# A change to a kernel

A Trainium2 kernel in raw Bass. Each change is traced through the code before it is run; then its result is given, and at the end why.

## The inputs

From the reference program:

~~~python
D_MODEL = 2048
BATCH = 1
SEQ = 256
DEPTH = 1
HEAD_DIM = 128
ATTN_Q_HEADS = 8
ATTN_KV_HEADS = 2
ATTN_GROUP = ATTN_Q_HEADS // ATTN_KV_HEADS
WINDOW = 128
ATTN_BLOCK = 128
ROPE_THETA = 10000.0
RET_HEADS = 8
RET_QK_DIM = 128
RET_V_DIM = 256
RET_CHUNK = 128
PEER_HEADS = 8
PEER_N_KEYS = 128
PEER_N_EXPERTS = PEER_N_KEYS * PEER_N_KEYS
PEER_TOPK = 16
PEER_KEY_DIM = 256
PEER_HALF_DIM = PEER_KEY_DIM // 2
PEER_TOKEN_BLOCK = 128
NORM_EPS = 1e-6
ATTN_Q_W = ATTN_Q_HEADS * HEAD_DIM
ATTN_KV_W = ATTN_KV_HEADS * HEAD_DIM
RET_QK_W = RET_HEADS * RET_QK_DIM
RET_V_W = RET_HEADS * RET_V_DIM
IN_WIDTHS = (ATTN_Q_W, ATTN_KV_W, ATTN_KV_W, RET_QK_W, RET_QK_W, RET_V_W, RET_V_W, D_MODEL, D_MODEL)
IN_WIDTH = ATTN_Q_W + 2 * ATTN_KV_W + 2 * RET_QK_W + 2 * RET_V_W + 2 * D_MODEL
D_MIX = D_MODEL
ATT_HEADS = (D_MIX // 2) // HEAD_DIM
D_ATT = ATT_HEADS * HEAD_DIM
D_RNN = D_MIX - D_ATT
RNN_BLOCKS = 8
RNN_BLOCK = D_RNN // RNN_BLOCKS
CONV_WIDTH = 4
LRU_C = 8.0
def setup_inputs(seed=0):
    out = dict(first_inputs(seed))
    for name, value in second_inputs(seed + 1).items():
        if name != "x":
            out[name + "_2"] = value
    return out
def setup_inputs(seed=0):
    import zlib
    import numpy as np
    out = dict(_drawn_inputs(seed))
    spreads = {}
    factors = {'attn_sinks': 3.276,
     'mix_norm_2': 3.021,
     'b_forget_2': 3.424,
     'q_norm_2': 8.0,
     'k_norm_2': 4.865,
     'b_rec_gate_2': 21.521,
     'b_in_gate_2': 8.0,
     'ple_norm_2': 64.0,
     'ffn_norm_2': 6.499}
    for name, (base, spread) in spreads.items():
        noise = np.random.default_rng([zlib.crc32(name.encode()), seed]).standard_normal(out[name].shape)
        drawn = base * np.exp(spread * noise) if base else spread * noise
        out[name] = __import__('jax').numpy.asarray(drawn.astype(out[name].dtype))
    for name, factor in factors.items():
        out[name] = (out[name] * factor).astype(out[name].dtype)
    return out
~~~

## The kernel

This version passes the check below. Parts that the changes do not touch are left out, as marked.

~~~python
import concourse.bass as bass
from concourse import mybir
from contextlib import ExitStack
P = 128
D = 2048
T2 = 2
KC = D // P
CH = 512
SLOTS = 4
UNIT = 4096
HEADS = 8
HD = 128
EXPERTS = 32
DE = 256
CAP = 64
# ... lines 16 to 24 left out
GATE_A, GATE_R = P1W, P1W + D
Q2, K2, V2, RN2, P2W = 0, 1024, 2048, 3072, 4096
W2_F, W2_RX, W2_RG = 3072, 3080, 4104
DOWN_ROWS = 3
def order_of_units():
    order = [("in", u) for u in range(30)]
    gates = [[("gate", 0, n, which, half) for which in range(2) for half in range(2)] for n in range(4)]
# ... lines 32 to 42 stand in the diff
    return order + [("ple", j) for j in range(8)]
IN1 = [(QA, 1024), (KA, 512), (QR, 1024), (KR, 1024), (VR, 1024), (VR + 1024, 1024), (GR, 1024), (GR + 1024, 1024)]
SETS = 15
# ... lines 46 to 64 stand in the diff
        spare = [3] if 12 <= n < P else [4] if n >= P else []
        ring = [0, 1, 2] + spare
        b = min(ring, key=lambda b: seen.get(b, (-1, 0))[0])
        earlier, count = seen.get(b, (None, 0))
        rows.append((b, earlier, count + 1))
        seen[b] = (n, count + 1)
    return rows
UP_ROWS = rows_of_up()
# ... lines 73 to 80 left out
CHUNK_E = [("rx", 0), ("rx", 1), ("q", 0), ("q", 1), ("k", 0), ("k", 1), ("rg", 0), ("rg", 1),
           ("v", 0), ("v", 1)]
def steps_of_first_block():
    after = {3: [("rope", 0)], 4: [("x1",)], 5: [("rope", 1)], 6: [("tr", QA, QA, 1024)], 7: [("tr", KA, KA, 256)],
             9: [("S", 0), ("S", 1)], 11: [("T", 0), ("T", 1)], 12: [("V", 0), ("V", 1)], 13: [("rope", 2)],
             14: [("rope", 3)], 16: [("tr", QR, QR, 1024)], 18: [("tr", KR, KR, 1024)], 20: [("gains",)]}
# ... lines 87 to 89 left out
def steps_beside_picks():
    pe, act, dve = {}, {}, {}
# ... lines 92 to 103 stand in the diff
        put(pe, x + 3, "keys", 0, c)
        put(act, x + 4, "keys", 0, c)
# ... lines 106 to 114 stand in the diff
    put(dve, x + 2, "rope1", 0)
    put(pe, x + 3, "turn_in1", 0, QA, 6)
# ... lines 117 to 159 left out
        put(act, y + j // 2 * 2 + 1, "turn_ret", j)
    at = y + 4
# ... lines 162 to 171 stand in the diff
            elif name == "att":
                put(dve, x + 1, "weigh", c)
            elif name == "ret":
# ... lines 175 to 184 left out
            else:
                y = x + 2 * (c // 2)
                put(act, y + 1, "query", 1, c)
# ... lines 188 to 191 left out
        if name == "mix":
            put(dve, x + 4, "sum1", 1)
            put(act, x + 5, "root1", 1)
# ... lines 195 to 201 stand in the diff
        put(act, start - 2, "root2", t)
        if t == 1:
# ... lines 204 to 206 left out
            put(pe, start - 3, "route", 0, range(KC))
# ... lines 208 to 212 left out
        put(dve, start - 1, "rstd2", t)
        for i, key in enumerate([key for key in ORDER if key[:2] == ("in2", t)]):
# ... lines 215 to 223 stand in the diff
        put(dve, start + 1 + 3 * hop, "soft2", t)
        for c in range(6):
            put(act, x[c] + hop, "in2", t, c)
        for j in range(2):
            put(pe, x[j] + hop + 1, "turn_rx", t, j)
            put(act, x[j] + 2 * hop + 1, "turn_rx", t, j)
        y = x[1] + 3 * hop + 1
        put(dve, y, "conv", t)
        y += 2
        for g in range(2):
            put(pe, y + g * (1 + hop), "gates2", t, g)
            put(act, y + g * (1 + hop) + hop, "gates2", t, g)
        y += 1 + hop
        put(pe, y + hop + 1, "sums", t)
        put(act, y + 2 * hop + 1, "sums", t)
        put(dve, y + 2 * hop + 1, "sums", t)
        z = y + 2 * hop if t == 0 else start + 10
        put(act, z, "lru1", t)
        put(dve, z + hop, "lru1", t)
        put(act, z + 2 * hop, "lru2", t)
        put(dve, z + 3 * hop, "lru2", t)
        for w in range(2):
            y = x[3 + 2 * w]
            put(dve, y + 2 * hop, "qk1", t, w)
            put(act, y + 3 * hop, "qk", t, w)
            put(dve, y + 4 * hop, "qk2", t, w)
            put(pe, y + 4 * hop + 1, "turn_qk", t, w)
            put(act, y + 5 * hop + 1, "turn_qk", t, w)
        y += 5 * hop + 2
        for c in (6, 7):
            put(act, x[c] + hop, "in2", t, c)
        for j in range(2):
            r = max(y, x[6 + j] + hop + 1)
            put(pe, r, "turn_rg", t, j)
            put(dve, r + hop, "turn_rg", t, j)
        for c in (8, 9):
            put(act, max(x[c] + hop, r + 2 * hop), "in2", t, c)
# ... lines 261 to 273 left out
        else:
            a = max(y, r - 1, x[9] - 2)
            for g in range(2):
# ... lines 277 to 282 left out
                put(act, a + g + 1, "T", n)
# ... lines 284 to 290 stand in the diff
                put(pe, y + 1, "turn3", 1, c)
                put(dve, y, "turn3", 1, c)
                put(pe, y + 2, "route", 1, range(4 * c, 4 * c + 4))
        put(dve, y + 3 * hop, "sum3", t)
        put(act, y + 4 * hop, "root3", t)
        put(dve, y + 5 * hop, "rstd3", t)
    ticks = max(pe) + 1
    return pe, act, dve, fifth, ticks
def two_blocks(nc, A, consts, out):
# ... lines 300 to 305 left out
    with ctx:
# ... lines 307 to 310 left out
        H = sb("H", [P, T2, D])
        XT = sb("XT", [P, T2, D])
        XS = sb("XS", [P, T2, D])
        W = sb("W", [P, SLOTS, UNIT])
# ... lines 315 to 318 left out
        WR = sb("WR", [P, KC, 36])
        WF = sb("WF", [P, KC, 8])
# ... lines 321 to 323 left out
        GP = sb("GP", [P, KC])
# ... lines 325 to 337 left out
        P1 = big[:, 0:2 * P1W].rearrange("p (t n) -> p t n", t=2)
        KDEC = big[:, 15360:16384].rearrange("p (h d) -> p h d", h=8)
        IN = big[:, 18432:18688].rearrange("p (b c) -> p b c", b=2)
        STATE = P1[:, 1, GR:GR + D].rearrange("p (h e) -> p h e", h=8)
# ... lines 342 to 360 left out
        P2 = big[:, 0:12288].rearrange("p (t n) -> p t n", t=2)[:, :, 0:P2W]
# ... lines 362 to 379 left out
        XTE = XS[:, :, :].rearrange("p b (k s) -> p b k s", k=KC)
# ... lines 381 to 438 left out
        bank = [ctx.enter_context(nc.psum_tensor(f"bank{i}", [P, CH], f32)) for i in range(8)]
        w_loaded = [sem(f"w_loaded{s}") for s in range(SLOTS)]
        w_used = sem("w_used")
# ... lines 442 to 462 left out
        mixed, turned1, kept1, sums_ready, root_ready, inverted = (
            sem(n) for n in ("mixed", "turned1", "kept1", "sums_ready", "root_ready", "inverted"))
# ... lines 465 to 497 left out
        gu_loaded = [sem(f"gu_loaded{s}") for s in range(SLOTS)]
# ... lines 499 to 501 left out
        ple_loaded, up_done, out_ready, out_stored = (
# ... lines 503 to 509 stand in the diff
            return D if key[1] == 1 and key[0] in WIDE else 1024 if key[0] in ("in2", "out2") and key[1] == 0 else CH
# ... lines 511 to 517 stand in the diff
            return W[:, half_slot(half, e), :].rearrange("p (g n) -> p g n", g=2)
        def packed(k):
# ... lines 520 to 522 left out
        def down_row(n):
            b = n % DOWN_ROWS
            return W[:, 2 + b // 2, (b % 2) * D:(b % 2 + 1) * D]
        def up_row(n):
            b = UP_ROWS[n][0]
            return (W[:, 3, D:2 * D], XS[:, 0, :], XS[:, 1, :], XT[:, 0, :], XT[:, 1, :])[b]
# ... lines 529 to 544 left out
        def query_out(t, c):
            return bank[4 + (c if t else c % 2)]
# ... lines 547 to 560 left out
        def att(n):
            if n < 2:
                return P1, QA, KA, VA, SM1[:, n, :, :], PT1[:, n:n + 1, :]
            return (P1, QA, KA, VA, SMQ, PTQ) if n < 4 else (P2, Q2, K2, V2, SM, PT)
        @block.sync
        def _(sp):
            w_in, w_ab, w_rb, w_out = A["w_in"][0], A["w_attn_branch"][0], A["w_ret_branch"][0], A["w_out"][0]
            w_q, w2, w_out2, w_pg = A["w_peer_query"][0], A["w_in_2"][0], A["w_out_2"][0], A["w_ple_gate_2"][0]
            col = {"q": Q2, "k": K2, "v": V2, "rx": W2_RX, "rg": W2_RG}
            def rows(w, half, c):
                return w.rearrange("(k p) n -> p k n", p=P)[:, 8 * half:8 * half + 8, ds(c, CH)]
            wide_from = {"gate_a": w_in[:, GATE_A:GATE_A + D], "gate_r": w_in[:, GATE_R:GATE_R + D], "att": w_ab,
                         "ret": w_rb, "mix": w_out, "query": w_q}
# ... lines 574 to 590 stand in the diff
                    return rows(w_in, key[4], (GATE_R if key[3] else GATE_A) + CH * key[2])
                if kind == "att":
                    return rows(w_ab, 0, CH * key[2])
                if kind == "ret":
# ... lines 595 to 602 stand in the diff
                if kind == "out2":
                    return rows(w_out2, key[3], CH * key[2])
                return rows(w_pg, key[1] % 2, CH * (key[1] // 2))
            def load(i):
                if EARLIER[i] is not None:
                    sp.wait_ge(w_used, EARLIER[i] + 1)
                sp.dma_start(slot(i, columns(ORDER[i])), source(ORDER[i])).then_inc(w_loaded[SLOT[i]], 16)
# ... lines 610 to 624 left out
            for i in range(9, INDEX["mix", 0, 0, 0]):
                load(i)
            sp.wait_ge(ret_kept, HEADS)
# ... lines 628 to 643 stand in the diff
            for i in range(INDEX["in2", 1, 1, 0], UG):
                load(i)
# ... lines 646 to 649 left out
            def load_half(half, e, expert):
                to = half_of(half, e)
                loaded = gu_loaded[half_slot(half, e)]
                run = slice(half * D, (half + 1) * D)
# ... lines 654 to 657 left out
            for half in range(2):
                for e in range(2):
                    sp.wait_ge(w_used, UG - 3 + 2 * half + e)
# ... lines 661 to 687 left out
            for j in range(8):
                if j < SLOTS:
                    sp.wait_ge(gu_loaded[SLOT[UG + j]], n_rounds * (32 * PAIRS) + 32)
# ... lines 691 to 697 left out
        def _(pool):
            pool.wait_ge(w_used, 2)
# ... lines 700 to 712 left out
            pool.wait_ge(w_used, 8)
# ... lines 714 to 718 left out
            pool.wait_ge(w_used, INDEX["query", 0, 1, 0])
            pool.wait_ge(merged, 4)
            pool.wait_ge(keys_turned, 2)
            for n in range(PICKS):
# ... lines 723 to 728 left out
                pool.indirect_dma_start(down_row(n), None, down_t, row).then_inc(down_in[n % DOWN_ROWS], 16)
                b, earlier, _ = UP_ROWS[n]
# ... lines 731 to 737 stand in the diff
            n_rounds = pool.value_load(rounds[0:1, 0:1], min_val=1, max_val=MAX_ROUNDS)
# ... lines 739 to 757 left out
        def _(pe):
            turns = 0
            def xt(k, t):
                return XT[:, t, k * P:(k + 1) * P]
            def turn_raw():
                for k in range(KC):
# ... lines 764 to 770 left out
            def unit_in(u):
# ... lines 772 to 774 left out
                pe.wait_ge(w_loaded[SLOT[u]], LANDED[u])
                for k in range(8):
                    if q == 0 and k % 4 == 0:
                        pe.wait_ge(xt_act if k else xt_dve, half + 1)
                    mm = pe.matmul(bank[q % 4][:, :], xt(8 * half + k, 0), slot(u)[:, k, :],
                                   start=half == 0 and k == 0, stop=half == 1 and k == 7)
                mm.then_inc(w_used, 1)
# ... lines 782 to 789 stand in the diff
                    last = pe.transpose(out[:, b * P:(b + 1) * P], src[:, b * P:(b + 1) * P], ident)
                return last
            def gate_unit(n, which, half):
# ... lines 793 to 797 left out
                unit(("gate", 0, n, which, half), gate_out(gi)[:, :], lambda k: xt(8 * half + k, 0), half == 0, half == 1)
            def att_unit(n):
# ... lines 800 to 805 left out
                unit(("att", 0, n), bank[branch_bank(n)][:, :], lambda k: P1[:, 0, QA + k * P:QA + (k + 1) * P], True, True)
            def ret_unit(n, half):
                unit(("ret", 0, n, half), bank[branch_bank(n) + 1][:, :],
# ... lines 809 to 812 left out
            def bank_free(name, c):
# ... lines 814 to 818 left out
                elif name in ("gate_r", "att"):
                    pe.wait_ge(gate_kept, 8 + 4 * (name == "att") + c + 1)
                elif name == "ret":
                    pe.wait_ge(weighed, c + 1)
                elif name == "mix":
                    pe.wait_ge(merged_kept, 4 + c + 1)
# ... lines 825 to 845 stand in the diff
                if half == 0 and c < 2:
# ... lines 847 to 851 left out
                unit(("mix", 0, c, half), mix_out(0, c)[:, :],
                     lambda k: P1[:, 0, GR + (8 * half + k) * P:GR + (8 * half + k + 1) * P], half == 0, half == 1)
            def turn1(t, c):
                pe.wait_ge(mixed, 4 * t + c + 1)
                if t == 0 and c >= 2:
                    pe.wait_ge(kept1, c - 1)
                elif t == 0:
# ... lines 859 to 873 stand in the diff
                    pe.wait_ge(qt_kept, c)
                elif t == 0:
                    pe.wait_ge(kept1, 4)
# ... lines 877 to 887 left out
            def route(t, ks):
                for k in ks:
                    mm = pe.matmul(bank[4 if t == 0 else 6][:, 0:36], xt(k, t), WR[:, k, :], start=k == 0, stop=k == KC - 1)
                if ks[-1] == KC - 1:
                    mm.then_inc(routed, 1)
            def turn(src, n):
# ... lines 894 to 899 left out
                for c in range(0, n, CH):
# ... lines 901 to 905 left out
                    last.then_inc(turned, 1)
# ... lines 907 to 913 stand in the diff
                    if j == 0 and g == 0:
# ... lines 915 to 917 left out
                    for k in range(ks):
                        mm = pe.matmul(bank[4 + c][:, :], xt(ks * j + k, 1), slot(i, width)[:, k, c * CH:(c + 1) * CH],
                                       start=j == 0 and k == 0, stop=ks * j + k == KC - 1)
                mm.then_inc(w_used, 1)
# ... lines 922 to 969 left out
            def scores(n):
                nonlocal scored_so_far
                buf, cq, ck, _, _, _ = att(n)
# ... lines 973 to 1003 left out
            def turn_probs(n):
                _, _, _, _, sm, _ = att(n)
# ... lines 1006 to 1013 left out
            def values(n):
                buf, _, _, cv, _, pt = att(n)
# ... lines 1016 to 1112 left out
            turn(GR, D)
# ... lines 1114 to 1130 left out
            for c in range(1, 4):
                mix_unit(c, 0)
                turn1(0, c - 1)
# ... lines 1134 to 1141 stand in the diff
                pe.wait_ge(x2_ready, t + 1)
                if t == 1:
                    pe.wait_ge(out2_added, 4)
                    pe.wait_ge(attn_kept, 6)
                turn_four(bank[c], H[:, t, c * CH:(c + 1) * CH]).then_inc(turned2, 1)
            def paired_unit(key, lhs, first, last):
# ... lines 1148 to 1165 stand in the diff
                        pe.wait_ge(out2_added, 2)
# ... lines 1167 to 1175 stand in the diff
                elif c >= 2 and half == 0:
                    pe.wait_ge(in2_kept, 10 + c - 1)
                unit(("in2", 1, c, half), bank[c % 2][:, :], lambda k: xt(8 * half + k, 1), half == 0, half == 1)
            def out2_unit(c, half):
# ... lines 1180 to 1187 left out
                at = RN2 if half else Q2
                unit(("out2", 1, c, half), out2_out(1, c)[:, :], lambda k: P2[:, 1, at + k * P:at + (k + 1) * P],
                     half == 1, half == 0)
            def forget_gate(t):
                pe.wait_ge(kept2, 4 * t + 4)
                for k in range(KC):
                    mm = pe.matmul(bank[2][:, 0:8], xt(k, t), WF[:, k, :], start=k == 0, stop=k == KC - 1)
                mm.then_inc(fl_done, 1)
            def turn_rx(t, j):
# ... lines 1197 to 1199 left out
                at = RN2 + j * CH
                turn_four(bank[3 - j], P2[:, t, at:at + CH]).then_inc(rx_turned, 1)
# ... lines 1202 to 1220 left out
            def turn_qk(t, w):
# ... lines 1222 to 1224 left out
                for j in range(2):
# ... lines 1226 to 1228 left out
                    turn_four(bank[2 + j], P2[:, t, at:at + CH]).then_inc(qk_turned, 1)
            def turn_rg(t, j):
                pe.wait_ge(in2_kept, 10 * t + 7 + j)
                pe.wait_ge(qk_kept, 4 * t + 3 + j)
                at = RN2 + j * CH
                turn_four(bank[2 + j], P2[:, t, at:at + CH]).then_inc(rg_turned, 1)
# ... lines 1235 to 1244 left out
            for n in range(TICKS):
                if n < PICKS:
                    if n == P:
                        pe.wait_ge(s_kept, 8)
                    b, _, count = UP_ROWS[n]
                    pe.wait_ge(up_in[b], 16 * count)
# ... lines 1251 to 1255 left out
                for kind, *what in BESIDE_PE.get(n, ()):
                    if kind in WIDE and what[0] == 1:
# ... lines 1258 to 1272 left out
                    elif kind == "query":
                        query_unit(*what[1:])
# ... lines 1275 to 1282 left out
                    elif kind == "out2":
# ... lines 1284 to 1304 left out
                    elif kind == "route":
                        t, ks = what
                        pe.wait_ge(kept3, 4 * t + ks[-1] // 4 + 1)
                        if t == 1 and ks[0] == 0:
                            pe.wait_ge(probs_kept, 8)
                        route(t, ks)
# ... lines 1311 to 1323 left out
            for k in range(KC):
# ... lines 1325 to 1340 left out
            with pe.Fori(0, n_rounds) as r:
                with pe.Fori(0, PAIRS // 2) as i:
                    for p in range(2):
# ... lines 1344 to 1346 left out
                        for half in range(2):
                            for e in range(2):
                                pe.wait_ge(gu_loaded[half_slot(half, e)], r * (32 * PAIRS) + i * 64 + 32 * (p + 1))
                            for k in range(8):
                                for e in range(2):
                                    lo, hi = e * CAP, (e + 1) * CAP
                                    mm = pe.matmul(bank[2][lo:hi, :], XTE[:, p, 8 * half + k, lo:hi], moving(half, e, k),
# ... lines 1354 to 1368 left out
                        for n in range(4):
                            for f in range(2):
                                for e in range(2):
                                    lo, hi = e * CAP, (e + 1) * CAP
                                    mm = pe.matmul(bank[4 + n][lo:hi, :], HIDT[:, p, f, lo:hi], WD[:, e, f, n * CH:(n + 1) * CH],
# ... lines 1374 to 1387 left out
            for n in range(4):
# ... lines 1389 to 1397 left out
                for j in range(2):
                    u = UG + 2 * n + j
                    pe.wait_ge(w_loaded[SLOT[u]], LANDED[u])
                    for t in range(T2):
                        for k in range(8):
                            if n == 0 and t == 0:
                                pe.wait_ge(xt_dve if k % 2 else xt_act, 4 + (8 * j + k) // 2 + 1)
                            mm = pe.matmul(bank[2 * (n % 2) + t][:, :], xt(8 * j + k, t), slot(u)[:, k, :],
                                           start=j == 0 and k == 0, stop=j == 1 and k == 7)
                    mm.then_inc(w_used, 1)
        @block.scalar
        def _(act):
            def root_mean_square(ready, value, done):
# ... lines 1411 to 1414 left out
                act.activation(rms, ss, ACT.Sqrt, scale=1.0 / D, bias=eps).then_inc(done, 1)
            def keep_norm(which):
                for k in range(0, KC, 2):
# ... lines 1418 to 1427 left out
            def first_root(t):
                act.activation(XS[:, 1, :], H[:, t, :], ACT.Square, accum_out=ss[:, t:t + 1])
                act.drain()
                act.activation(rms[:, t:t + 1], ss[:, t:t + 1], ACT.Sqrt, scale=1.0 / D, bias=eps).then_inc(rms_ready, 1)
# ... lines 1432 to 1435 left out
            def root(ready, value, t, done):
                act.wait_ge(ready, value)
                act.activation(rms[:, t:t + 1], ss[:, t:t + 1], ACT.Sqrt, scale=1.0 / D, bias=eps).then_inc(done, 1)
            def square_tile(ready, t, done):
                act.wait_ge(ready, t + 1)
                act.drain()
                act.activation(P2[:, t, 0:D], H[:, t, :], ACT.Square, accum_out=ss[:, t:t + 1])
                act.drain()
                act.activation(rms[:, t:t + 1], ss[:, t:t + 1], ACT.Sqrt, scale=1.0 / D, bias=eps).then_inc(done, 1)
# ... lines 1445 to 1452 left out
            def keep_in1_turned(m, dst, b):
                act.wait_ge(turned, TURNS + m + 1)
                w = 256 if m == 2 else CH
# ... lines 1456 to 1462 stand in the diff
                    act.wait_ge(ret_out, HEADS + 4 * (g - 5))
                for c in range(width // CH):
# ... lines 1465 to 1471 left out
            def exps(n):
                _, _, _, _, sm, _ = att(n)
                _, _, nk = group(n)
# ... lines 1475 to 1482 left out
            def keep_probs(n):
                _, _, _, _, _, pt = att(n)
                _, _, nk = group(n)
# ... lines 1486 to 1498 left out
            def keep_scaled(t):
# ... lines 1500 to 1503 left out
                act.activation(XS[:, t, :].rearrange("p (k d) -> p k d", k=KC), H[:, t, :].rearrange("p (d k) -> p k d", k=KC),
                               ACT.Copy, scale=rstd[:, t:t + 1]).then_inc(xs_ready, 1)
            def keep_attended(n):
                buf, cq, _, _, _, _ = att(n)
                h0, t, _ = group(n)
# ... lines 1509 to 1516 left out
            for u in range(30):
                if u % 2:
                    c = u // 2
                    act.wait_ge(w_used, u + 1)
# ... lines 1521 to 1539 left out
            def keep_gate(n, which):
                act.wait_ge(w_used, INDEX["gate", 0, n, which, 1] + 1)
# ... lines 1542 to 1549 left out
            def keep_merged(t, n):
                act.wait_ge(merged_turned, 4 * t + n + 1)
                act.activation(P1[:, t, GR + n * CH:GR + (n + 1) * CH], bank[4 + n if t else branch_bank(n) + 1][:, :],
# ... lines 1553 to 1559 stand in the diff
                    act.wait_ge(query_turned, 4 * t + c - 1)
                act.activation(QN[:, c % 2, :], query_out(t, c)[:, :], ACT.Copy).then_inc(query_kept, 1)
# ... lines 1562 to 1571 left out
            def keep_keys(half):
                act.wait_ge(keys_turned, half + 1)
                if half == 0:
                    act.wait_ge(w_used, INDEX["ret", 0, 3, 1] + 1)
# ... lines 1576 to 1583 left out
            keep_turned(QR, D)
# ... lines 1585 to 1602 left out
            def gate_exps(g):
                act.wait_ge(best_ready, g + 1)
                gates = gate_all[:, g // 4, (g % 4) * BATCH:(g % 4 + 1) * BATCH]
# ... lines 1606 to 1612 stand in the diff
                if name == "v":
                    act.wait_ge(rnn_kept, 2 * t + 2)
                at = {"q": Q2, "k": K2, "v": V2, "rx": RN2, "rg": RN2}[name] + j * CH
                act.activation(P2[:, t, at:at + CH], bank[c % 2][:, :], ACT.Gelu_apprx_tanh if name == "rg" else ACT.Copy,
                               scale=rstd[:, t:t + 1]).then_inc(in2_kept, 1)
            gate_exps(0)
            for n in range(TICKS):
# ... lines 1620 to 1636 left out
                for kind, *what in BESIDE_ACT.get(n, ()):
# ... lines 1638 to 1657 left out
                    elif kind == "query":
# ... lines 1659 to 1706 left out
                    elif kind == "turn_qk":
                        t, w = what
                        for j in range(2):
                            at = w * 1024 + j * CH
                            act.wait_ge(qk_turned, 4 * t + 2 * w + j + 1)
                            act.activation(P2[:, t, at:at + CH], bank[2 + j][:, :], ACT.Copy).then_inc(qk_kept, 1)
# ... lines 1713 to 1732 left out
            for k in range(0, KC, 2):
# ... lines 1734 to 1752 left out
            for n in range(4):
                act.wait_ge(w_used, UG + 2 * n + 2)
# ... lines 1755 to 1760 left out
        def _(dve):
            TT, TS, STT = dve.tensor_tensor, dve.tensor_scalar, dve.scalar_tensor_tensor
            def scale_turned(which):
                for k in range(1, KC, 2):
# ... lines 1765 to 1779 left out
            def rope(t, at, heads):
# ... lines 1781 to 1783 left out
                spare = XSf[:, 0:1024] if t == 0 else P1[:, 1, VR + 1024:VR + D]
# ... lines 1785 to 1810 left out
            def prepare(n):
                _, _, _, _, sm, _ = att(n)
# ... lines 1813 to 1836 left out
            def normalize(n):
                _, _, _, _, sm, _ = att(n)
                _, _, nk = group(n)
# ... lines 1840 to 1869 left out
            def norm_ret():
# ... lines 1871 to 1880 left out
                TT(g, P1[:, 1, VR:VR + D], g, ALU.mult).then_inc(ret_ready, 1)
# ... lines 1882 to 1919 left out
            TT(P1[:, 0, GR:GR + D], P1[:, 0, VR:VR + D], P1[:, 0, GR:GR + D], ALU.mult).then_inc(ret_ready, 1)
            def merge(n):
                dve.wait_ge(w_used, INDEX["ret", 0, n, 1] + 1)
# ... lines 1923 to 1930 left out
            def weigh(c):
                dve.wait_ge(*wide_done("att", c))
# ... lines 1933 to 1935 left out
            def merge_wide(c):
                dve.wait_ge(*wide_done("ret", c))
# ... lines 1938 to 1942 left out
            def add_mix(t, c):
                if t == 0:
                    dve.wait_ge(w_used, INDEX["mix", 0, c, 1] + 1)
# ... lines 1946 to 1949 left out
            def keep1(t, c):
                dve.wait_ge(turned1, 4 * t + c + 1)
                scale_four(XT[:, t, c * CH:(c + 1) * CH], turn_out(t, c), 1, c).then_inc(kept1, 1)
# ... lines 1953 to 1968 left out
            def choose(g):
# ... lines 1970 to 1972 left out
                for half in range(2):
                    lo = 8 * half
                    for h, q in blocks:
                        dve.max(TV[:, h, q, lo:lo + 8], S[t][:, 2 * (h0 + h) + q, :])
                    yield
                    dve.drain()
                    for h, q in blocks:
                        dve.max_index(TIU[:, h, q, lo:lo + 8], TV[:, h, q, lo:lo + 8], S[t][:, 2 * (h0 + h) + q, :])
# ... lines 1981 to 1994 left out
                for half in range(2):
                    lo = 8 * half
                    for h in range(2):
                        dve.max(BV[:, h, lo:lo + 8], CAND[:, h, :])
                    yield
                    dve.drain()
                    for h in range(2):
                        dve.max_index(PU[:, 0, h, lo:lo + 8], BV[:, h, lo:lo + 8], CAND[:, h, :])
# ... lines 2003 to 2016 left out
                places = iota[:, 0:16].unsqueeze(1).unsqueeze(1).to_broadcast([P, 2, 16, 16])
                hot = HOT
                for q in range(2):
                    TT(hot, PF[:, q, :, :].unsqueeze(3).to_broadcast([P, 2, 16, 16]), places, ALU.is_equal)
# ... lines 2021 to 2133 left out
            def qk1(t, w):
                dve.wait_ge(in2_kept, 10 * t + 4 + 2 * w)
                x = P2[:, t, w * 1024:(w + 1) * 1024]
# ... lines 2137 to 2140 left out
            def qk2(t, w):
# ... lines 2142 to 2147 left out
                x = P2[:, t, w * 1024:(w + 1) * 1024].rearrange("p (h d) -> p h d", d=HD)
# ... lines 2149 to 2151 left out
            for _ in choose(0):
                pass
            coming = iter(())
            for n in range(TICKS):
# ... lines 2156 to 2169 left out
                for kind, *what in BESIDE_DVE.get(n, ()):
# ... lines 2171 to 2221 left out
                    elif kind == "turn_rg":
                        t, j = what
                        dve.wait_ge(rg_turned, 2 * t + j + 1)
                        TT(P2[:, t, RN2 + j * CH:RN2 + (j + 1) * CH].rearrange("p (b s) -> p b s", b=4),
# ... lines 2226 to 2228 left out
                        prepare(*what)
                    elif kind == "P":
# ... lines 2231 to 2237 stand in the diff
                        t, c = what
                        dve.wait_ge(turned3, 4 * t + c + 1)
# ... lines 2240 to 2339 left out
            for k in range(1, KC, 2):
# ... lines 2341 to 2424 left out
INPUTS = ["x", "attn_norm", "w_in", "attn_sinks", "w_attn_branch", "w_ret_branch", "w_out", "ffn_norm",
# ... lines 2426 to 2430 left out
def kernel(**inputs):
# ... lines 2432 to 2442 left out
    out = nc.dram_tensor("out", (1, 2 * P, D), mybir.dt.float32, kind="ExternalOutput").ap()
# ... lines 2444 to 2446 left out
~~~

## The check

Each version is built for the chip and then run in the instruction-level simulator with its race detector on. The run must end, and the outputs must be finite and agree with the reference within bounds. A version can fail by a data race, a semaphore race, a deadlock, NaN or inf, wrong values, a read of memory that it has not written, or a refusal by the build. The simulator fills memory that was never written with NaN and refuses most reads of bytes that still belong to an earlier tile.

## Change 1, to the kernel above

~~~diff
--- before.py
+++ after.py
@@ -32,11 +32,11 @@
     branch = [[("att", 0, n)] + [("ret", 0, n, half) for half in range(2)] for n in range(4)]
     order += gates[0] + gates[1] + branch[0] + gates[2] + branch[1] + gates[3] + branch[2] + branch[3]
     order += [("mix", 0, c, half) for c in range(4) for half in range(2)]
-    order += [("query", 0, c, half) for c in range(4) for half in range(2)]
-    order += [("in1", 1, g, j) for g in range(8) for j in range(2 if g == 1 else 4)]
+    order += [("query", 0, c, j) for c in range(4) for j in range(4 if c else 2)]
+    order += [("in1", 1, g, j) for g in range(8) for j in range(4 if g == 1 else 8)]
     for name in WIDE:
-        order += [(name, 1, j) for j in range(4 if name == "att" else 8)]
-    order += [("in2", 0, g, j) for g in range(5) for j in range(4)]
+        order += [(name, 1, j) for j in range(8 if name == "att" else 16)]
+    order += [("in2", 0, g, j) for g in range(5) for j in range(8)]
     order += OUT2[0]
     order += [("in2", 1, c, half) for c in range(10) for half in range(2)]
     order += OUT2[1]
@@ -46,19 +46,26 @@
 IN1_SETS = [SETS + sum(width // CH for _, width in IN1[:g]) for g in range(9)]
 TURNS = 11
 WIDE = ("gate_a", "gate_r", "att", "ret", "mix", "query")
-OUT2 = [[("out2", 0, g, j) for g in range(2) for j in (2, 3, 0, 1)],
+OUT2 = [[("out2", 0, g, j) for g in range(2) for j in (4, 5, 6, 7, 0, 1, 2, 3)],
         [("out2", 1, c, half) for half in (1, 0) for c in range(4)]]
 ORDER = order_of_units()
 INDEX = {key: i for i, key in enumerate(ORDER)}
-TWO_SLOTS, FOUR_AGAIN = INDEX["query", 0, 1, 0], INDEX["in2", 1, 0, 0]
+HALVES, WHOLE_AGAIN = INDEX["query", 0, 1, 0], INDEX["in2", 1, 0, 0]
 UG = INDEX["ple", 0]
-SLOT, LANDED, EARLIER = [], [], []
-for _i in range(len(ORDER)):
-    _slot = _i % SLOTS if _i < TWO_SLOTS else (_i - TWO_SLOTS) % 2 if _i < FOUR_AGAIN else (_i - FOUR_AGAIN) % SLOTS
-    _before = [j for j in range(_i) if SLOT[j] == _slot]
-    EARLIER.append(_before[-1] if _before else None)
-    SLOT.append(_slot)
-    LANDED.append(16 * (len(_before) + 1))
+def places_of_units():
+    places, landed, earlier, signals = [], [], [], [0] * SLOTS
+    for i in range(len(ORDER)):
+        half = HALVES <= i < WHOLE_AGAIN
+        s = (i - HALVES if half else i - WHOLE_AGAIN if i >= WHOLE_AGAIN else i) % SLOTS
+        lo, hi = (2048 * s, 2048 * (s + 1)) if half else (UNIT * s, UNIT * (s + 1))
+        there = [j for j in range(i) if places[j][0] == s or places[j][1] < hi and lo < places[j][2]]
+        signals[s] += 16
+        places.append((s, lo, hi))
+        landed.append(signals[s])
+        earlier.append(there[-1] if there else None)
+    return places, landed, earlier
+PLACES, LANDED, EARLIER = places_of_units()
+SLOT = [place[0] for place in PLACES]
 def rows_of_up():
     rows, seen = [], {}
     for n in range(PICKS):
@@ -92,12 +99,12 @@
     def put(table, tick, *step):
         table.setdefault(tick, []).append(step)
     when = {}
-    for i in range(4):
-        key = ("query", 0, 2 + i // 2, i % 2)
-        when[key] = int(i * 2.3)
+    for i in range(8):
+        key = ("query", 0, 2 + i // 4, i % 4)
+        when[key] = int(i * 1.15)
         put(pe, when[key], *key)
     for c in (2, 3):
-        x = when["query", 0, c, 1]
+        x = when["query", 0, c, 3]
         put(act, x + 1, "query", 0, c)
         put(pe, x + 2, "turn_query", 0, c)
         put(act, x + 3, "turn_query", 0, c)
@@ -106,9 +113,9 @@
     at = x + 4
     last = []
     for i, key in enumerate([key for key in ORDER if key[:2] == ("in1", 1)]):
-        when[key] = at + i if i < 6 else int(at + 6 + (i - 6) * 1.25)
+        when[key] = at + i // 2 if i < 12 else int(at + 6 + (i - 12) * 0.625)
         put(pe, when[key], *key)
-        if i + 1 in (4, 6, 10, 14, 18, 22, 26, 30):
+        if i + 1 in (8, 12, 20, 28, 36, 44, 52, 60):
             last.append(when[key])
     x = last[0]
     put(act, x + 1, "in1", 0)
@@ -162,10 +169,10 @@
     for name in WIDE:
         units = [key for key in ORDER if key[:2] == (name, 1)]
         for i, key in enumerate(units):
-            when[key] = int(at + i * 1.1)
+            when[key] = int(at + i * 0.55)
             put(pe, when[key], *key)
         x = when[units[-1]]
-        at = max(at + len(units) * 1.1, x + 2)
+        at = max(at + len(units) * 0.55, x + 2)
         for c in range(4):
             if name in ("gate_a", "gate_r"):
                 put(act, x + 1, "gate", 1, WIDE.index(name), c)
@@ -195,7 +202,7 @@
             put(dve, x + 6, "rstd1", 1)
     fifth = x + 5
     for t in range(T2):
-        start, pace, hop = (134, 4, 1) if t == 0 else (261, 1, 0)
+        start, pace, hop = (134, 2, 1) if t == 0 else (261, 1, 0)
         put(dve, start - 5, "sum", t)
         put(act, start - 4, "final", t)
         put(dve, start - 3, "final", t)
@@ -215,9 +222,9 @@
             when[key] = start + i * pace
             put(pe, start + i * pace, *key)
         for i, key in enumerate(OUT2[t]):
-            when[key] = start + (20 + i) * pace
+            when[key] = start + ((20 if t else 40) + i) * pace
             put(pe, when[key], *key)
-        x = {c: when["in2", 1, c, 1] if t else when["in2", 0, c // 2, 3] for c in range(10)}
+        x = {c: when["in2", 1, c, 1] if t else when["in2", 0, c // 2, 7] for c in range(10)}
         put(pe, start + 1, "forget", t)
         put(dve, start + 1 + hop, "soft1", t)
         put(act, start + 1 + 2 * hop, "soft", t)
@@ -284,7 +291,7 @@
                 put(pe, a + g + 2, "V", n)
                 put(act, a + g + 2, "V", n)
         for c in range(4):
-            y = when["out2", 1, c, 0] if t else when["out2", 0, c // 2, 1]
+            y = when["out2", 1, c, 0] if t else when["out2", 0, c // 2, 3]
             put(dve, y + hop, "out2", t, c)
             put(act, y + 2 * hop, "squares3", t, c)
             if t == 1:
@@ -503,7 +510,11 @@
             sem(n) for n in ("ple_loaded", "up_done", "out_ready", "out_stored"))
         block = ctx.enter_context(nc.Block())
         def slot(i, n=CH):
-            return W[:, SLOT[i], :].rearrange("p (k n) -> p k n", n=n)
+            _, lo, hi = PLACES[i]
+            return W[:, :, :].rearrange("p s n -> p (s n)")[:, lo:hi].rearrange("p (k n) -> p k n", n=n)
+        def depth(key):
+            _, lo, hi = PLACES[INDEX[key]]
+            return (hi - lo) // columns(key)
         def columns(key):
             if key[0] == "in1":
                 return IN1[key[2]][1]
@@ -511,7 +522,7 @@
         def wide_done(name, c):
             if c < 3:
                 return wide_chunk, 3 * WIDE.index(name) + c + 1
-            return w_used, INDEX[name, 1, 3 if name == "att" else 7] + 1
+            return w_used, INDEX[name, 1, 7 if name == "att" else 15] + 1
         def half_slot(half, e):
             return 2 * half + e
         def half_of(half, e):
@@ -574,17 +585,20 @@
             def source(key):
                 kind, t = key[0:2]
                 if kind == "in1":
-                    at, width = IN1[key[2]]
-                    ks = 4096 // width
-                    return w_in.rearrange("(k p) n -> p k n", p=P)[:, ks * key[3]:ks * key[3] + ks, at:at + width]
-                if t == 1 and kind in WIDE:
-                    return wide_from[kind].rearrange("(k p) n -> p k n", p=P)[:, 2 * key[2]:2 * key[2] + 2, :]
-                if t == 0 and kind == "in2":
-                    at = col[CHUNK_E[2 * key[2]][0]]
-                    return w2.rearrange("(k p) n -> p k n", p=P)[:, 4 * key[3]:4 * key[3] + 4, at:at + 1024]
-                if t == 0 and kind == "out2":
-                    at = 1024 * key[2]
-                    return w_out2.rearrange("(k p) n -> p k n", p=P)[:, 4 * key[3]:4 * key[3] + 4, at:at + 1024]
+                    w, at = w_in, IN1[key[2]][0]
+                elif t == 1 and kind in WIDE:
+                    w, at = wide_from[kind], 0
+                elif kind == "query":
+                    w, at = w_q, CH * key[2]
+                elif t == 0 and kind == "in2":
+                    w, at = w2, col[CHUNK_E[2 * key[2]][0]]
+                elif t == 0 and kind == "out2":
+                    w, at = w_out2, 1024 * key[2]
+                else:
+                    w, at = None, 0
+                if w is not None:
+                    n, ks = columns(key), depth(key)
+                    return w.rearrange("(k p) n -> p k n", p=P)[:, ks * key[-1]:ks * key[-1] + ks, at:at + n]
                 if kind == "in":
                     return rows(w_in, key[1] % 2, CH * (key[1] // 2))
                 if kind == "gate":
@@ -595,8 +609,6 @@
                     return rows(w_rb, key[3], CH * key[2])
                 if kind == "mix":
                     return rows(w_out, key[3], CH * key[2])
-                if kind == "query":
-                    return rows(w_q, key[3], CH * key[2])
                 if kind == "in2":
                     name, n = CHUNK_E[key[2]]
                     return rows(w2, key[3], col[name] + CH * n)
@@ -628,16 +640,16 @@
             sp.dma_start(HN[0], A["ffn_norm"].to_broadcast([P, D])).then_inc(grow_loaded, 16)
             for i in range(INDEX["mix", 0, 0, 0], INDEX["query", 1, 0]):
                 load(i)
-            sp.wait_ge(w_used, INDEX["ret", 1, 7] + 1)
+            sp.wait_ge(w_used, INDEX["ret", 1, 15] + 1)
             sp.dma_start(HN[1], A["ffn_norm"].to_broadcast([P, D])).then_inc(grow_loaded, 16)
-            for i in range(INDEX["query", 1, 0], INDEX["in2", 0, 0, 2]):
+            for i in range(INDEX["query", 1, 0], INDEX["in2", 0, 0, 4]):
                 load(i)
             sp.wait_ge(peer_scored, 8)
             sp.dma_start(WREC, A["w_rec_gate_2"][0].rearrange("b i j -> i b j")).then_inc(lru_loaded, 16)
             sp.dma_start(WING, A["w_in_gate_2"][0].rearrange("b i j -> i b j")).then_inc(lru_loaded, 16)
             sp.wait_ge(dotted, P)
             sp.dma_start(GROW, A["final_norm"].unsqueeze(0).to_broadcast([P, D])).then_inc(grow_loaded, 16)
-            for i in range(INDEX["in2", 0, 0, 2], INDEX["in2", 1, 1, 0]):
+            for i in range(INDEX["in2", 0, 0, 4], INDEX["in2", 1, 1, 0]):
                 load(i)
             sp.wait_ge(dotted, PICKS)
             sp.wait_ge(added, PICKS)
@@ -731,7 +743,7 @@
                 if earlier is not None:
                     pool.wait_ge(added, earlier + 1)
                 elif b >= 3:
-                    pool.wait_ge(w_used, INDEX[("query", 1, 7) if b == 4 else ("query", 0, 3, 1)] + 1)
+                    pool.wait_ge(w_used, INDEX[("query", 1, 15) if b == 4 else ("query", 0, 3, 3)] + 1)
                 pool.sem_inc(gathers, 1)
                 pool.indirect_dma_start(up_row(n), None, up_t, row).then_inc(up_in[b], 16)
             pool.wait_ge(rounds_ready, 1)
@@ -782,8 +794,9 @@
             def unit(key, out, lhs, first, last):
                 i = INDEX[key]
                 pe.wait_ge(w_loaded[SLOT[i]], LANDED[i])
-                for k in range(8):
-                    mm = pe.matmul(out, lhs(k), slot(i)[:, k, :], start=first and k == 0, stop=last and k == 7)
+                ks = depth(key)
+                for k in range(ks):
+                    mm = pe.matmul(out, lhs(k), slot(i)[:, k, :], start=first and k == 0, stop=last and k == ks - 1)
                 mm.then_inc(w_used, 1)
             def turn_four(out, src):
                 for b in range(4):
@@ -825,21 +838,19 @@
                 else:
                     pe.wait_ge(kept1, 4 + c + 1)
             def wide_unit(name, j):
-                i, count = INDEX[name, 1, j], 4 if name == "att" else 8
+                i, count = INDEX[name, 1, j], 8 if name == "att" else 16
                 first, last = j == 0, j == count - 1
                 at = {"att": QA, "ret": QR, "mix": GR}.get(name)
                 pe.wait_ge(w_loaded[SLOT[i]], LANDED[i])
                 if first and name in ("mix", "query"):
                     for c in range(3):
                         bank_free(name, c)
-                w = slot(i, D)
-                for c, k in [(c, k) for c in range(4) for k in range(2)] if first or last else [(c, k) for k in range(2) for c in range(4)]:
-                    if first and k == 0:
+                lhs = xt(j, 1) if at is None else P1[:, 1, at + j * P:at + (j + 1) * P]
+                for c in range(4):
+                    if first:
                         bank_free(name, c)
-                    b = 2 * j + k
-                    lhs = xt(b, 1) if at is None else P1[:, 1, at + b * P:at + (b + 1) * P]
-                    mm = pe.matmul(bank[4 + c][:, :], lhs, w[:, k, c * CH:(c + 1) * CH], start=first and k == 0, stop=last and k == 1)
-                    if last and k == 1 and c < 3:
+                    mm = pe.matmul(bank[4 + c][:, :], lhs, slot(i, D)[:, 0, c * CH:(c + 1) * CH], start=first, stop=last)
+                    if last and c < 3:
                         mm.then_inc(wide_chunk, 1)
                 mm.then_inc(w_used, 1)
             def mix_unit(c, half):
@@ -859,15 +870,16 @@
                     pe.wait_ge(merged, 4)
                     pe.wait_ge(merged_kept, 4)
                 turn_four(turn_out(t, c), H[:, t, c * CH:(c + 1) * CH]).then_inc(turned1, 1)
-            def query_unit(c, half):
-                if half == 0 and c >= 2:
+            def query_unit(c, j):
+                if j == 0 and c >= 2:
                     pe.wait_ge(query_kept, c - 1)
-                elif half == 0:
+                elif j == 0:
                     pe.wait_ge(mixed, 4)
                     pe.wait_ge(merged_kept, 4)
                 if c == 0:
-                    pe.wait_ge(kept1, 2 + 2 * half)
-                unit(("query", 0, c, half), query_out(0, c)[:, :], lambda k: xt(8 * half + k, 0), half == 0, half == 1)
+                    pe.wait_ge(kept1, 2 + 2 * j)
+                ks = 4 if c else 8
+                unit(("query", 0, c, j), query_out(0, c)[:, :], lambda k: xt(ks * j + k, 0), j == 0, ks * j + ks == KC)
             def turn_query(t, c):
                 pe.wait_ge(query_kept, 4 * t + c + 1)
                 if t == 0 and c:
@@ -907,7 +919,7 @@
                     turns += 1
             def in1_unit(g, j):
                 at, width = IN1[g]
-                ks = 4096 // width
+                ks = depth(("in1", 1, g, j))
                 i = INDEX["in1", 1, g, j]
                 pe.wait_ge(w_loaded[SLOT[i]], LANDED[i])
                 for c in range(width // CH):
@@ -1134,8 +1146,8 @@
                 mix_unit(c, 1)
             turn1(0, 3)
             for c in range(2):
-                query_unit(c, 0)
-                query_unit(c, 1)
+                for j in range(4 if c else 2):
+                    query_unit(c, j)
                 turn_query(0, c)
                 key_scores(0, c)
             def turn2(t, c):
@@ -1148,18 +1160,18 @@
                 i = INDEX[key]
                 pe.wait_ge(w_loaded[SLOT[i]], LANDED[i])
                 for c in range(2):
-                    for k in range(4):
+                    for k in range(2):
                         mm = pe.matmul(bank[c][:, :], lhs(k), slot(i, 1024)[:, k, c * CH:(c + 1) * CH],
-                                       start=first and k == 0, stop=last and k == 3)
+                                       start=first and k == 0, stop=last and k == 1)
                 mm.then_inc(w_used, 1)
             def in2_pair(g, j):
                 if g == 0:
                     pe.wait_ge(kept2, 4)
                 elif j == 0:
                     pe.wait_ge(in2_kept, 2 * g)
-                paired_unit(("in2", 0, g, j), lambda k: xt(4 * j + k, 0), j == 0, j == 3)
+                paired_unit(("in2", 0, g, j), lambda k: xt(2 * j + k, 0), j == 0, j == 7)
             def out2_pair(g, j):
-                if j == 2:
+                if j == 4:
                     if g == 0:
                         pe.wait_ge(in2_kept, 10)
                     else:
@@ -1167,9 +1179,8 @@
                     pe.wait_ge(rnn_kept, 2)
                 elif j == 0:
                     pe.wait_ge(attn_kept, 6)
-                at = RN2 if j >= 2 else Q2
-                paired_unit(("out2", 0, g, j), lambda k: P2[:, 0, at + (4 * (j % 2) + k) * P:at + (4 * (j % 2) + k + 1) * P],
-                            j == 2, j == 1)
+                at = (RN2 if j >= 4 else Q2) + 2 * (j % 4) * P
+                paired_unit(("out2", 0, g, j), lambda k: P2[:, 0, at + k * P:at + (k + 1) * P], j == 4, j == 3)
             def in2_unit(c, half):
                 if c == 0:
                     pe.wait_ge(kept2, 6 + 2 * half)
@@ -1456,7 +1467,7 @@
                 act.activation(P1[:, 1, dst:dst + w], bank[b][:, 0:w], ACT.Copy).then_inc(turn_kept, 1)
             def keep_in1(g):
                 at, width = IN1[g]
-                act.wait_ge(w_used, INDEX["in1", 1, g, 1 if g == 1 else 3] + 1)
+                act.wait_ge(w_used, INDEX["in1", 1, g, 3 if g == 1 else 7] + 1)
                 if g == 5:
                     act.wait_ge(roped, 8)
                 if g >= 6:
@@ -1553,7 +1564,7 @@
                                ACT.Copy).then_inc(merged_kept, 1)
             def keep_query(t, c):
                 if t == 0:
-                    act.wait_ge(w_used, INDEX["query", 0, c, 1] + 1)
+                    act.wait_ge(w_used, INDEX["query", 0, c, 3 if c else 1] + 1)
                 else:
                     act.wait_ge(*wide_done("query", c))
                 if 4 * t + c >= 2:
@@ -1606,7 +1617,7 @@
                 act.activation(gates, gates, ACT.Exp).then_inc(gate_exp, 1)
             def keep_in2(t, c):
                 name, j = CHUNK_E[c]
-                act.wait_ge(w_used, INDEX[("in2", 1, c, 1) if t else ("in2", 0, c // 2, 3)] + 1)
+                act.wait_ge(w_used, INDEX[("in2", 1, c, 1) if t else ("in2", 0, c // 2, 7)] + 1)
                 act.wait_ge(inverted, norm_count(2, t))
                 if name == "rg":
                     act.wait_ge(rx_turned, 2 * t + j + 1)
@@ -2231,7 +2242,7 @@
                         normalize(*what)
                     elif kind == "out2":
                         t, c = what
-                        dve.wait_ge(w_used, INDEX[("out2", 1, c, 0) if t else ("out2", 0, c // 2, 1)] + 1)
+                        dve.wait_ge(w_used, INDEX[("out2", 1, c, 0) if t else ("out2", 0, c // 2, 3)] + 1)
                         h = H[:, t, c * CH:(c + 1) * CH]
                         TT(h, out2_out(t, c)[:, :], h, ALU.add).then_inc(out2_added, 1)
                     elif kind == "turn3":
~~~

### Trace

**Step 1, the diff in order.**
- `order_of_units`: query(0,c) gets 4 units for c≥1. in1 gets 8 per group (4 for g=1), wide names 16 (att 8), in2(0,g) 8.
- Placement: `PLACES`, `LANDED`, `EARLIER` and `SLOT` are recomputed. Halves of 2048 elements are used between query(0,1,0) and in2(1,0,0), on `w_loaded[0..3]`.
- Ticks change for queries, in1, wide, in2 and out2.
- `slot`, `depth`, `wide_done` and `source` change.
- SP and Pool wait indices change.
- `unit`, `wide_unit`, `query_unit`, `in1_unit`, `paired_unit`, `in2_pair` and `out2_pair` change (banks 0,1 and 4..7).
- ACT and DVE `w_used` indices change.

**Step 2, bytes of W.** In the half phase s=0..3 gives flat 0..2048, 2048..4096, 4096..6144 and 6144..8192, which is exactly old slots 0 and 1. `down_row` uses `W[:, 2 + b // 2, ...]`, flat 8192..14336. `up_row(0)` is `W[:, 3, D:2*D]`, flat 14336..16384. There is no overlap. Whole units in slots 2 and 3 end before query(0,1,0), and Pool has `pool.wait_ge(w_used, INDEX["query", 0, 1, 0])`. The bytes are disjoint in time as well.

**Step 3, transition into halves: can a load overwrite a live unit?** query(0,1,1) has s=1 and range 2048..4096. It overlaps whole slot 0 and shares the semaphore of whole slot 1. `there` collects both kinds, and `there[-1]` is the larger index. `w_used` rises once per unit in PE program order and matmuls complete in order, so that wait covers both. query(0,1,2) covers 4096..6144: old slot 1's bytes with semaphore 2, the same argument. At the exit, in2(1,0,0) covers 0..4096 and waits for the latest of halves 0 and 1. in2(1,0,1) covers halves 2 and 3 and also semaphore 1.

**Step 4, can two DMAs share one `w_loaded[s]`?** The Trainium skill's DMA page warns that a shared semaphore may fill from a later DMA. Here the next load on s waits until the preceding user of s has incremented `w_used`, and that PE unit waited for its own `LANDED`. One DMA per semaphore is in flight. `LANDED` counts by `signals[s]`, the same semaphore `load` increments.

**Step 5, shapes.** query(0,0,j): 4096/512 = 8 deep, j=0,1. query(0,1,j): 2048/512 = 4, j=0..3, stop at 4·3+4=16. in1 width 1024: depth 2, 8 units; width 512: depth 4, 4 units. Wide: depth 1, 16 rows; att has 8 for 1024 rows. in2(0): depth 2, 8 units. `source` takes rows `ks*key[-1]`, and PE uses `xt(ks*j+k)`; they match. out2 order is 4,5,6,7,0..3: j=4 reads RN2+0, j=7 reads RN2+768, j=3 reads Q2+768. `first` is j==4 and `last` is j==3, and source rows 2j..2j+1 agree with the old concatenation.

**Step 6, `wide_unit`.** Each unit writes four banks once, with start only at j=0 and stop only at the last j. The last unit increments `wide_chunk` for c=0,1,2 and `w_used` at c=3: three per name, as `wide_done` expects with index 15 or 7. Each group keeps its own bank, so one start does not clear another group.

**Step 7, consumers.** `keep_query` waits for j=3 (c≥1) or j=1 (c=0). `keep_in1` waits for 7 or 3, `keep_in2` for 7. The DVE out2 step waits for `("out2", 0, c//2, 3)`, the last in order. All are final units. `query_unit(0, j)` waits for kept1 at 2 and 4, before chunks 0..7 and 8..15.

**Step 8, SP order.** `ret,1,15` is waited for after every mix load has been issued, so PE can reach it. The loads up to in2(0,0,3) precede `peer_scored` 8; `dotted, P` is followed by in2(0,0,4), whose predecessor runs at tick 134. The final 28 whole units put UG-4 on slot 0, so `UG - 3 + 2 * half + e` still names the right unit.

**Step 9, query ticks and Pool.** Ticks are 0,1,2,3,4,5,6,8, nondecreasing. Row b=3 is first used at n=12 and waits for query(0,3,3) at tick 8. That does not close a cycle. `at` becomes 12 instead of 10.

**Step 10, in1: could PE wait on ACT while ACT waits on a later PE step?** g=0 ends at at+3, and g=1 starts at at+4, the tick of ACT's keep; the old table had the same spacing. For g=6, i=51 gives at+30 and ACT is at at+31; in1(7,0), i=52, is also at at+31. Previously ACT was at at+31 as well. `keep_in1(6)` waits for `ret_out` at HEADS+4, and the PE steps giving it are left out. They depend on the VR groups, whose ends move from at+19 to at+20 and from at+24 to at+25. A cycle needs one of those heads at or after in1(7,0) in PE order. The printed lines do not show one.

**Step 11, wide end against tick 128.** From a start A, the old last query was near A+50. Now each 16-unit name spans about 10 ticks: gate_a ends at A+8 with the next at A+10, gate_r to A+20, att to A+25, ret to A+36, mix to A+47, query x near A+55. With the in1 delay of 3 the total slip is about 8, assuming the omitted line for A is a plain offset. Row b=4 is first used at n=128 and its gather needs query(1,15). in1 ends near 47, so for this wait alone A would need to exceed about 72 to cause deadlock. `fifth = x + 5` moves as well. The steps of `choose` after it are left out, so their margin to 128 is the least certain item.

**Step 12, second layer.** in2(0,g) ends at 134+16g+14, ACT keeps at +15, and the next group starts at +16: no cycle. The last group keeps at 213 and out2 starts at 214. `attn_kept` 6 is needed at (40+4)·2+134 = 222, as before, while attention moves 2 later. out2 ends at 228 and 244, well before 256.

**Step 13, weighing.** Data movement, counts and shapes close. The riskiest new access is the half load over two whole slots, closed by `there[-1]` with the in-order `w_used`. What remains is a schedule that slips by a few ticks, which could deadlock, and no printed line shows such a cycle. The forecast is a pass, with deadlock as the alternative.

Verdict before the run: it passes the check (chance of passing: 66 in 100).

### Result

The version passed the check. It also gave the right result on a Trainium2 chip.

## Why change 1 passed

A near version failed with a semaphore race:

~~~text
SemaphoreRace: SP (I-197) increments semaphore 101:w_loaded1 from 272 to 288 and is not ordered after PE (I-4536)'s wait for it >= 272, which can be met by SP (I-189) (incremented it to 272) and also by this update: on hardware the wait may pass after either.
~~~

From that version to this one:

~~~diff
--- before.py
+++ after.py
@@ -59,5 +59,5 @@
         s = (i - HALVES if half else i - WHOLE_AGAIN if i >= WHOLE_AGAIN else i) % SLOTS
         lo, hi = (2048 * s, 2048 * (s + 1)) if half else (UNIT * s, UNIT * (s + 1))
-        there = [j for j in range(i) if places[j][1] < hi and lo < places[j][2]]
+        there = [j for j in range(i) if places[j][0] == s or places[j][1] < hi and lo < places[j][2]]
         signals[s] += 16
         places.append((s, lo, hi))
~~~

The easiest place to break is the first half load on each of semaphores 1 to 3, because bytes and semaphore then belong to different earlier units; on semaphore 0 both belong to unit 64. `HALVES` is 30+16+4+8+8+2 = 68, so query(0,1,1) is unit 69, with s=1 and elements 2048 to 4096. Its bytes lie in whole slot 0, last used by unit 64. Its semaphore `w_loaded1` was last raised by unit 65, the seventeenth unit on slot 1: 16·17 = 272.

The near version collected only byte overlaps, so `EARLIER` was 64 and SP waited for `w_used` 65. PE could then still be at unit 65's wait for 272 while SP issued the load that raises the semaphore to 288. That is the message's pair. Ids I-189 and I-197 fit loads four units apart, two instructions each (the mapping to units is likely).

Here `places[j][0] == s or` adds unit 65. `there[-1]` is 65, `sp.wait_ge(w_used, EARLIER[i] + 1)` waits for 66, and unit 65 passed its wait before incrementing `w_used`. Before the change each slot had its own bytes and semaphore together, so one predecessor covered both.

The rule behind the message, for a `>=` wait that relies on a DMA's increment, as here: an increment that the wait did not count must be ordered after that wait or after the increments that the wait counted. The near version's load was ordered after neither. The Trainium skill's DMA page gives the chip's side: two DMAs in flight on one semaphore can fill the count early. The near version on the chip: not run.

The trace in hindsight. Steps 3 and 4 decided it: query(0,1,1) "shares the semaphore of whole slot 1", and "One DMA per semaphore is in flight" follows from the wait on the preceding user.

Recounted and right: query ticks 0,1,2,3,4,5,6,8; wide end A+55 against A+50; last in2 keep 213, out2 start 214; 28 whole units before UG.

Steps 10, 11 and 12 rested partly on left-out lines: the PE steps behind `ret_out`, the start A of the wide units, the ticks after `fifth`, and how first-tile attention is placed. The pass settles that these slips close no deadlock under the checker, and the chip run gave the right result as well.

To carry over. When buffers are re-cut so that a load's bytes and its completion semaphore have different previous users, check that the load waits for both: the last reader of the bytes and the last waiter on the semaphore (here both are PE units counted in order by `w_used`, so waiting for the later one covers both). For the semaphore it is also enough that the load is ordered after the increments which that waiter counts.
